# A change to a kernel

A Trainium2 kernel in raw Bass. Each change is traced through the code before it is run; then its result is given, and at the end why.

## The inputs

From the reference program:

~~~python
D_MODEL = 1024
BATCH = 1
SEQ = 1024
DEPTH = 1
HEAD_DIM = 64
N_HEADS_DIL = D_MODEL // (2 * HEAD_DIM)
N_HEADS_NA = D_MODEL // (2 * HEAD_DIM)
WIDTH_DIL = N_HEADS_DIL * HEAD_DIM
WIDTH_NA = N_HEADS_NA * HEAD_DIM
MIX_WIDTH = WIDTH_DIL + WIDTH_NA
DIL_PATTERNS = ((128, 1), (512, 4), (2048, 16))
DIL_BLOCK = 64
GRID_W = 64
NA_WIN_ROWS = 8
NA_WIN_COLS = 16
NA_Q_ROWS = 4
NA_Q_COLS = 16
NA_K_COLS = 32
N_GROUPS = 4
EXPERTS_PER_GROUP = 4
N_EXPERTS = N_GROUPS * EXPERTS_PER_GROUP
TOP_K_EXPERT = 2
D_EXPERT = 256
RMS_EPS = 1e-6
NEG_INF = -1e30
D_MIX = D_MODEL
EPS = 1e-6
GLA_HEADS = 4
GLA_DV_TOTAL = D_MIX // 2
GLA_DK_TOTAL = GLA_DV_TOTAL // 2
GLA_DK = GLA_DK_TOTAL // GLA_HEADS
GLA_DV = GLA_DV_TOTAL // GLA_HEADS
GLA_LOW_RANK = 16
GLA_GATE_NORM = 16.0
GLA_CHUNK = 64
S5_WIDTH = D_MIX // 4
S5_GROUP = 16
S5_GROUPS = S5_WIDTH // S5_GROUP
S5_STATE = 64
S5_DT_MIN = 1e-3
S5_DT_MAX = 1e-1
RG_WIDTH = D_MIX // 4
RG_HEADS = 4
RG_HEAD_DIM = RG_WIDTH // RG_HEADS
def setup_inputs(seed=0):
    out = dict(first_inputs(seed))
    for name, value in second_inputs(seed + 1).items():
        if name != "x":
            out[name + "_2"] = value
    return out
def setup_inputs(seed=0):
    import zlib
    import numpy as np
    out = dict(_drawn_inputs(seed))
    spreads = {}
    factors = {'b_group': 5.342,
     'b_router': 3.451,
     's5_lambda_re_2': 200.0,
     's5_lambda_im_2': 34.92,
     's5_log_dt_2': 30.344,
     's5_c_re_2': 21.416,
     's5_b_re_2': 8.0,
     's5_b_im_2': 8.0,
     's5_c_im_2': 8.0}
    for name, (base, spread) in spreads.items():
        noise = np.random.default_rng([zlib.crc32(name.encode()), seed]).standard_normal(out[name].shape)
        drawn = base * np.exp(spread * noise) if base else spread * noise
        out[name] = __import__('jax').numpy.asarray(drawn.astype(out[name].dtype))
    for name, factor in factors.items():
        out[name] = (out[name] * factor).astype(out[name].dtype)
    return out
~~~

## The kernel

This version passes the check below. Parts that the changes do not touch are left out, as marked.

~~~python
import concourse.bass as bass
from concourse import mybir
from contextlib import ExitStack
import numpy as np
P = 128
S = 1024
D = 1024
NT = D // P
HALF = 512
DH = 64
NH = 16
NEG = -1e30
EPS = 1e-6
SLOTS = 4
RING = 4
STRIP = 1920
NF, NI = 7 * P, 5 * P
N_EXP, N_GRP, EPG = 16, 4, 4
F_EXP = 256
NBLK = 2 * S // P + N_EXP - 1
# ... lines 21 to 26 stand in the diff
_at = 0
for _name, _n in (("norm_mix", 8), ("g_out", 8), ("norm_ffn", 8), ("norm_final", 8), ("attn_norm", 8),
                  ("gk_bias", 2), ("gla_norm", 1), ("lam_re", 8), ("lam_im", 8), ("log_dt", 8), ("s5_d", 2),
                  ("b_glu", 2), ("s5_norm", 2), ("rg_w", 8), ("rg_cb", 2), ("rg_ba", 2), ("rg_bx", 2),
                  ("rg_lam", 2), ("rg_norm", 2), ("mlp_norm", 8), ("ff_w", 3 * FF), ("ff_cb", FF), ("final_norm", 8)):
# ... lines 32 to 43 left out
def build(nc, xT, params, w_in, w_out, w_moe, w_in2, w_out2, w_up, w_down, dil_strip, na_strip, s5_b, s5_c, out):
    f32, i32, u32 = mybir.dt.float32, mybir.dt.int32, mybir.dt.uint32
    ALU, ACT, AX = mybir.AluOpType, mybir.ActivationFunctionType, mybir.AxisListType
    x_slots = nc.dram_tensor("x_slots", (NBLK * P, D), f32, kind="Internal").ap()
    y_slots = nc.dram_tensor("y_slots", (NBLK * P, D), f32, kind="Internal").ap()
    ctx = ExitStack()
    with ctx:
        def sb(name, shape, dt=f32):
# ... lines 52 to 60 stand in the diff
        s5p = sb("s5p", [P, 26, 8])
        sp4 = sb("sp4", [P, 2])
        epsc = sb("epsc", [P, 1])
        negm = sb("negm", [P, 4])
        den = sb("den", [P, 4])
# ... lines 66 to 71 stand in the diff
            return cst[:, MCOLS[name] + c:MCOLS[name] + c + n]
        ones, ident = mat("ones"), mat("ident")
        mix_ones = ones
        w_loaded = [sem(f"w_loaded{i}") for i in range(RING)]
        mm_done = sem("mm_done")
        x_loaded = [sem(f"x_loaded{i}") for i in range(4)]
        cst_loaded = sem("cst_loaded")
        strip_loaded = [sem(f"strip_loaded{i}") for i in range(2)]
        x_again = sem("x_again")
        s5_loaded = sem("s5_loaded")
        zero_set, slots_zeroed, x_scattered = sem("zero_set"), sem("slots_zeroed"), sem("x_scattered")
        expert_dma = [sem(f"expert_dma{i}") for i in range(XBUF)]
        expert_loaded, blocks_done = sem("expert_loaded"), sem("blocks_done")
        block_loaded = [sem(f"block_loaded{i}") for i in range(2)]
        y_stored = [sem(f"y_stored{i}") for i in range(3)]
        y_gathered = [sem(f"y_gathered{i}") for i in range(4)]
        member_ready, rank_read, dispatch_ready, xtm_ready = (
            sem("member_ready"), sem("rank_read"), sem("dispatch_ready"), sem("xtm_ready"))
        xT_ready, up_ready, hT_ready, y_ready, ysum_ready = (
            sem("xT_ready"), sem("up_ready"), sem("hT_ready"), sem("y_ready"), sem("ysum_ready"))
        ysum_added = sem("ysum_added")
# ... lines 93 to 98 stand in the diff
        h_ready = sem("h_ready")
        gdiff_ready, gexp_done, tdiff_ready, texp_done = (
            sem("gdiff_ready"), sem("gexp_done"), sem("tdiff_ready"), sem("texp_done"))
        silu_ready = sem("silu_ready")
        in2_ready = sem("in2_ready")
        qz_ready, onep_ready, s5v_ready, pool_link, s5c_ready = (sem(n) for n in ("qz_ready", "onep_ready", "s5v_ready", "pool_link", "s5c_ready"))
        conv_ready, gates_ready, tanh_ready, root_ready, ggate_ready, rg_ready = (
            sem("conv_ready"), sem("gates_ready"), sem("tanh_ready"), sem("root_ready"), sem("ggate_ready"), sem("rg_ready"))
        s5b_ready, s5bT_ready, s5x_ready, s5y_ready, s5g_ready, s5s_ready, s5_ready = (
            sem("s5b_ready"), sem("s5bT_ready"), sem("s5x_ready"), sem("s5y_ready"), sem("s5g_ready"), sem("s5s_ready"), sem("s5_ready"))
        s5in_ready, gk_biased, gexps_used, decay_ready, gk_abs, gk_exp, gk_ln, bc_ready, gexps, gprods, klT_ready, state_ready, intra_ready, o_ready, gsilu, gla_ready = (
            sem(n) for n in ("s5in_ready", "gk_biased", "gexps_used", "decay_ready", "gk_abs", "gk_exp", "gk_ln", "bc_ready", "gexps", "gprods", "klT_ready", "state_ready",
                             "intra_ready", "o_ready", "gsilu", "gla_ready"))
        conv0_ready, conv1_ready, gelu_ready, ffact_ready = (
            sem("conv0_ready"), sem("conv1_ready"), sem("gelu_ready"), sem("ffact_ready"))
        dve_link, act_link = sem("dve_link"), sem("act_link")
# ... lines 115 to 125 stand in the diff
            return at[0] - k
        norms = []
        sq_base = [0]
# ... lines 129 to 144 stand in the diff
        use_s, use_t, use_o = {}, {}, {}
        for t in range(NU + LAG_O):
            if t < NU:
                use_s[t] = take(1)
            if 0 <= t - LAG_T < NU:
# ... lines 150 to 157 stand in the diff
        P_XTM = take(8)
        P_RANK = take(1)
        use_x, use_g, use_y, use_h = {}, {}, {}, {}
        for t in range(NBLK + 2):
            for lag, of in ((0, use_x), (1, use_g), (2, use_y), (1, use_h)):
                if 0 <= t - lag < NBLK:
                    of[t - lag] = take(1)
        P_YSUM = take(8)
# ... lines 166 to 186 left out
        P_KLT = take(2)
        P_KV = take(8)
        P_SC = take(4)
        P_O = []
        n_gla = []
        for h in range(4):
# ... lines 193 to 201 stand in the diff
        for u in range(NU):
            emptied[use_s[u]], emptied[use_t[u]], emptied[use_o[u]] = (scores_ready, u + 1), (pT_ready, u + 1), (heads_done, u + 1)
        emptied[P_ROUTE], emptied[P_RANK] = (gdiff_ready, 1), (rank_read, 1)
        for b in range(NBLK):
            emptied[use_x[b]], emptied[use_g[b]] = (xT_ready, b + 1), (up_ready, b + 1)
            emptied[use_h[b]], emptied[use_y[b]] = (hT_ready, b + 1), (y_ready, b + 1)
        for m in range(8):
            emptied[P_OUT + m] = (h_ready, m + 1)
# ... lines 210 to 216 stand in the diff
        for m in range(19):
            emptied[MAIN[m]] = (in2_ready, m + 1)
        for m in range(2):
            emptied[P_S5T + m] = (s5bT_ready, m + 1)
            emptied[P_GLU + m] = (s5s_ready, m + 1)
            emptied[P_GK + m] = (gk_biased, m + 1)
            emptied[P_KLT + m] = (klT_ready, m + 1)
        for m in range(4):
            emptied[P_RG[m]] = (gates_ready, m + 1)
# ... lines 226 to 236 stand in the diff
            return W[:, p0:p0 + 2, :]
        EC, ES, TA, TB = [Wp[19], Wp[21]], [Wp[20], Wp[22]], Wp[23], Wp[24]
# ... lines 239 to 245 stand in the diff
              "w2": (368, 8), "t4": (376, 32), "v4b": (408, 32), "c4": (440, 32), "tm": (472, 8), "gs": (480, 8),
              "t5": (488, 32), "nblk": (520, 16), "ends": (536, 16), "start": (552, 16), "fe": (568, NBLK), "fq": (600, NBLK),
              "s1": (640, 128), "s2": (768, 128), "member": (896, 128), "p1": (1024, 8), "p2": (1032, 8),
              "p1i": (1040, 8), "p2i": (1048, 8), "wait_i": (1056, NBLK), "page_i": (1088, NBLK), "ends_i": (1120, 16),
              "tot": (1152, 128), "base": (1280, 144), "cmp": (1424, 16 * NBLK), "ntok": (1936, 16)}
        routing = W[:, 8:10, :].rearrange("p a b -> p (a b)")
# ... lines 252 to 260 left out
        xw = W[:, 13:13 + XBUF * XPG, :].rearrange("p a b -> p (a b)")
        YG = [Wp[13 + i] for i in range(4)]
        @block.sync
        def _(sp):
            def experts():
                for e in range(N_EXP):
                    if e == 0:
                        sp.wait_ge(mm_done, done(use_o[NU - 1]))
                        sp.wait_ge(heads_done, NU)
                    if e == 2:
                        sp.wait_ge(mm_done, done(P_RANK - 1))
                    if e >= XBUF:
                        if e == XBUF:
                            sp.wait_ge(dispatch_ready, 1)
                        sp.wait_ge(blocks_done, sp.value_load(R("ends_i")[0:1, e - XBUF:e - XBUF + 1].bitcast(i32), min_val=1, max_val=NBLK + 1))
                    sp.dma_start(xw[:, (e % XBUF) * XPG * S:(e % XBUF + 1) * XPG * S], w_moe[e]).then_inc(expert_dma[e % XBUF], 16)
                    if e >= 1:
                        sp.wait_ge(expert_dma[(e - 1) % XBUF], 16 * ((e - 1) // XBUF + 1))
                        sp.sem_inc(expert_loaded, 1)
                sp.wait_ge(expert_dma[(N_EXP - 1) % XBUF], 16 * ((N_EXP - 1) // XBUF + 1))
                sp.sem_inc(expert_loaded, 1)
            for i in range(4):
                sp.dma_start(hT[:, 2 * i:2 * i + 2, :], xT[:, 2 * i:2 * i + 2, :]).then_inc(x_loaded[i], 16)
                if i == 0:
                    sp.dma_start(cst[:], params).then_inc(cst_loaded, 16)
            for u, src in enumerate(units):
# ... lines 287 to 298 stand in the diff
            sp.wait_ge(out_stored, 16 * NT)
        STRIPS = [hT[:, 0:2, :].rearrange("p a b -> p (a b)")[:, 0:STRIP],
                  hT[:, 2:4, :].rearrange("p a b -> p (a b)")[:, 0:STRIP]]
        SB = [hT[:, 4, :], hT[:, 5, :], W[:, 24, :]]
        PT = [hT[:, 6, :], hT[:, 7, :]]
# ... lines 304 to 329 stand in the diff
                for name in ("p1i", "p2i"):
                    pool.indirect_dma_start(x_slots, bass.IndirectOffsetOnAxis(ap=R(name)[:, tt:tt + 1].bitcast(u32), axis=0),
                                            Wp[tt], None, bounds_check=NBLK * P - 1, oob_is_err=True).then_inc(x_scattered, 16)
            pool.wait_ge(x_scattered, 16 * 2 * NT)
            for b in range(NBLK):
                if b >= 2:
                    pool.wait_ge(mm_done, done(use_x[b - 2]))
                pool.dma_start(XB[b % 2], x_slots[b * P:(b + 1) * P, :]).then_inc(block_loaded[b % 2], 16)
            for i in range(3):
                pool.wait_ge(y_stored[i], 16 * ((NBLK - i + 2) // 3))
            pool.wait_ge(mm_done, done(use_y[NBLK - 1]))
            for tt in range(NT):
                for r, name in enumerate(("p1i", "p2i")):
# ... lines 343 to 345 left out
                    pool.indirect_dma_start(YG[k], None, y_slots, bass.IndirectOffsetOnAxis(ap=R(name)[:, tt:tt + 1].bitcast(u32), axis=0),
                                            bounds_check=NBLK * P - 1, oob_is_err=True).then_inc(y_gathered[k], 16)
            pool.wait_ge(ysum_ready, NT)
            pool.dma_start(W[:, 10:12, :], s5_b).then_inc(s5_loaded, 16)
            pool.dma_start(Wp[18][:, 0:512], s5_c).then_inc(s5_loaded, 16)
            links = [0]
            def link(ins):
                links[0] += 1
                ins.then_inc(pool_link, 1)
                pool.wait_ge(pool_link, links[0])
            for j in range(8):
# ... lines 357 to 361 left out
                link(pool.tensor_tensor(QB, vr, es, ALU.mult))
                pool.tensor_tensor(vr, vr, ec, ALU.mult)
# ... lines 364 to 369 stand in the diff
                if n >= SLOTS:
                    pe.wait_ge(*emptied[n - SLOTS])
                return PS[n % SLOTS]
            def unit(u):
                pe.wait_ge(w_loaded[u % RING], 16 * (u // RING + 1))
                return ring[:, u % RING, :]
            def column_tile(u, n, rhs, kt=NT):
                ps, w = slot(n), unit(u)
                for half in range(2):
                    for k in range(kt):
                        mm = pe.matmul(ps[:, half * HALF:(half + 1) * HALF], w[:, k * P:(k + 1) * P],
# ... lines 381 to 386 stand in the diff
                    for k in range(NT):
                        mm = pe.matmul(ps[:, tt * P:(tt + 1) * P], lhs[k][:, tt * P:(tt + 1) * P],
                                       w[:, k * P:(k + 1) * P], start=(k == 0), stop=(k == NT - 1))
                mm.then_inc(mm_done, 1)
            def norm(c):
                ps = slot(c["use"])
                for t in range(c["tiles"]):
                    pe.wait_ge(sq_ready, c["sq0"] + t + 1)
                    for half in range(2):
                        mm = pe.matmul(ps[:, half * HALF:(half + 1) * HALF], ones,
                                       c["scratch"][t % 2][:, half * HALF:(half + 1) * HALF],
                                       start=(t == 0), stop=(t == c["tiles"] - 1))
# ... lines 399 to 415 stand in the diff
                                   k[:, c0:c1], start=True, stop=True)
                mm.then_inc(mm_done, 1)
# ... lines 418 to 433 left out
            pe.wait_ge(qkv_ready, 24)
            for t in range(NU + LAG_O):
                if t < NU:
                    scores(t)
                if 0 <= t - LAG_T < NU:
                    turn(t - LAG_T)
                if 0 <= t - LAG_O < NU:
# ... lines 441 to 449 stand in the diff
            for tt in range(NT):
                for k in range(NT):
                    mm = pe.matmul(ps[:, tt * 20:(tt + 1) * 20], Bp[k][:, tt * P:(tt + 1) * P],
# ... lines 453 to 462 left out
            pe.matmul(ps[:, HALF:HALF + P], ones, R("member"), start=True, stop=True).then_inc(mm_done, 1)
# ... lines 464 to 506 left out
            pe.wait_ge(normed, n_att2["index"] + 1)
# ... lines 508 to 607 left out
            for h in range(4):
# ... lines 609 to 612 left out
                for tt in range(NT):
                    o = ps[:, tt * P:(tt + 1) * P]
                    mm = pe.matmul(o, vv[:, tt, h * P:(h + 1) * P], Mp[h][:, tt * P:(tt + 1) * P], start=True, stop=False)
                    for c in range(2):
# ... lines 617 to 619 left out
                        mm = pe.matmul(ps[:, n * CH:(n + 1) * CH], states[m][r0:r0 + DH, n, :],
                                       Wp[PG_Q + m][r0:r0 + DH, n * CH:(n + 1) * CH], start=False, stop=(c == 1))
                mm.then_inc(mm_done, 1)
                norm(n_gla[h])
            pe.wait_ge(gla_ready, 4)
# ... lines 625 to 646 stand in the diff
            links = [0]
            def link(ins):
                links[0] += 1
                ins.then_inc(act_link, 1)
                act.wait_ge(act_link, links[0])
            def norm(c, gate=None):
                for t in range(c["tiles"]):
                    if gate is not None:
                        gate(t)
                    if c["sq0"] + t >= 2:
# ... lines 657 to 671 stand in the diff
                act.wait_ge(mm_done, done(n))
                ps = PS[n % SLOTS]
                if m < 16:
                    dst, src = Wp[m], ps[:, :]
                else:
                    dst = W[:, 16:24, (m - 16) * P:(m - 15) * P]
                    src = ps[:, :].rearrange("p (a b) -> p a b", a=NT)
                act.activation(dst, src, ACT.Copy, scale=DH ** -0.5 if m < 8 else 1.0).then_inc(qkv_ready, 1)
# ... lines 680 to 684 left out
                               accum_out=den[:, u % 4:u % 4 + 1]).then_inc(exp_done, 1)
            def copy_pT(u):
# ... lines 687 to 694 stand in the diff
            for t in range(NU + LAG_T):
                if t < NU:
                    expo(t)
                if t >= LAG_T:
                    copy_pT(t - LAG_T)
            def heads_gate(t):
# ... lines 701 to 706 stand in the diff
            act.wait_ge(gdiff_ready, 1)
            act.activation(R("gd"), R("gd"), ACT.Exp).then_inc(gexp_done, 1)
            act.wait_ge(tdiff_ready, 1)
            act.activation(R("d1"), R("d1"), ACT.Exp).then_inc(texp_done, 1)
            for tt in range(NT):
                act.wait_ge(mm_done, done(P_XTM + tt))
                act.activation(Wp[tt], PS[(P_XTM + tt) % SLOTS][:, :], ACT.Copy).then_inc(xtm_ready, 1)
            act.wait_ge(x_scattered, 16 * 2 * NT)
            def block_xT(b):
# ... lines 716 to 718 left out
                act.activation(XT[b % 2], PS[use_x[b] % SLOTS][:, :], ACT.Copy).then_inc(xT_ready, 1)
            def block_silu(b):
# ... lines 721 to 723 left out
                act.activation(SG[b % 2], PS[use_g[b] % SLOTS][:, 0:F_EXP], ACT.Silu).then_inc(silu_ready, 1)
# ... lines 725 to 734 left out
            def fin1_gate(t):
                act.wait_ge(normed, n_fin1["index"] + 1)
            norm(n_att2, fin1_gate)
            act.wait_ge(normed, n_att2["index"] + 1)
# ... lines 739 to 742 left out
            def take_out(count=1):
                for _ in range(count):
# ... lines 745 to 748 left out
                    if m < 14:
                        dst, src = dsts[m], ps[:, :]
                    elif m < 18:
                        dst, src = vdst[:, :, (m - 14) * P:(m - 13) * P], ps[:, :].rearrange("p (a b) -> p a b", a=NT)
                    else:
                        dst, src = Bp[0][0:16, :], ps[0:16, :]
                    act.activation(dst, src, ACT.Copy, scale=DH ** -0.5 if m in (6, 7) else 1.0).then_inc(in2_ready, 1)
            take_out(6)
            for c in range(2):
                act.wait_ge(mm_done, done(P_S5T + c))
                act.activation(BT[c], PS[(P_S5T + c) % SLOTS][:, :], ACT.Copy).then_inc(s5bT_ready, 1)
# ... lines 760 to 781 left out
            for c in range(2):
                n = P_GLU + c
                act.wait_ge(mm_done, done(n))
                act.activation(Wp[22 - c], PS[n % SLOTS][:, :], ACT.Sigmoid, bias=par("b_glu", c)).then_inc(s5s_ready, 1)
# ... lines 786 to 805 left out
            for m in range(2):
                n = P_KLT + m
                act.wait_ge(mm_done, done(n))
                act.activation(Wp[21 + m], PS[n % SLOTS][:, :], ACT.Copy).then_inc(klT_ready, 1)
            for h in range(4):
                act.activation(Wp[PG_G + h], Wp[PG_G + h], ACT.Silu).then_inc(gsilu, 1)
            for h in range(4):
# ... lines 813 to 816 left out
                act.activation(n_gla[h]["src"][0], PS[n % SLOTS][:, :], ACT.Copy).then_inc(o_ready, 1)
                act.wait_ge(o_ready, h + 1)
                norm(n_gla[h])
# ... lines 820 to 827 stand in the diff
                act.activation(Wp[22 + j % 3], PS[n % SLOTS][:, :], ACT.Identity, bias=par("ff_cb", j),
# ... lines 829 to 836 stand in the diff
            links = [0]
            def link(ins):
                links[0] += 1
                ins.then_inc(dve_link, 1)
                dve.wait_ge(dve_link, links[0])
            def norm(c, last=None):
                r = c["scratch"][2]
                dve.wait_ge(std_ready, c["index"] + 1)
# ... lines 845 to 850 stand in the diff
                        ins.then_inc(last, 1)
                if last is None:
# ... lines 853 to 859 stand in the diff
                return small[:, free.pop(0), :]
            def ts(out, a, s1, s2, op0, op1=ALU.bypass):
                if s2 is None:
# ... lines 863 to 867 left out
            def tt_(out, a, b, op, signal=None):
                ins = dve.tensor_tensor(out, a, b, op)
                if signal is None:
                    link(ins)
                else:
                    ins.then_inc(signal, 1)
# ... lines 874 to 1004 left out
            def head_out(u):
# ... lines 1006 to 1009 left out
                dve.tensor_copy(Bp[h // 2][r0:r0 + DH, i * P:(i + 1) * P], PS[n % SLOTS][0:DH, 0:P]).then_inc(heads_done, 1)
# ... lines 1011 to 1019 left out
            def add_to_h(n0, base):
                for m in range(8):
                    dve.wait_ge(mm_done, done(n0 + m))
                    dve.tensor_tensor(Hp[m], PS[(n0 + m) % SLOTS][:, :], Hp[m], ALU.add).then_inc(h_ready, 1)
# ... lines 1024 to 1036 left out
            dve.tensor_tensor(v3("gd", 4), g4, bc("gm", 4), ALU.subtract).then_inc(gdiff_ready, 1)
# ... lines 1038 to 1053 left out
            dve.tensor_tensor(R("d1"), R("m2"), R("m1"), ALU.subtract).then_inc(tdiff_ready, 1)
# ... lines 1055 to 1072 left out
            base = R("base")
# ... lines 1074 to 1104 left out
            dve.sem_inc(blocks_done, 1)
            dve.wait_ge(x_scattered, 16 * 2 * NT)
            def block_up(b):
# ... lines 1108 to 1110 left out
                dve.tensor_tensor(HA[b % 2], PS[use_g[b] % SLOTS][:, F_EXP:2 * F_EXP], SG[b % 2], ALU.mult).then_inc(up_ready, 1)
            def block_hT(b):
# ... lines 1113 to 1115 left out
                dve.tensor_copy(HAT[b % 2], PS[use_h[b] % SLOTS][:, 0:F_EXP]).then_inc(hT_ready, 1)
            def block_y(b):
                dve.wait_ge(mm_done, done(use_y[b]))
                dve.sem_inc(blocks_done, 1)
                if b >= 3:
                    dve.wait_ge(y_stored[b % 3], 16 * (b // 3))
                dve.tensor_copy(YB[b % 3], PS[use_y[b] % SLOTS][:, :]).then_inc(y_ready, 1)
# ... lines 1123 to 1126 left out
            for tt in range(NT):
# ... lines 1128 to 1135 left out
                cols = hT[:, :, tt * P:(tt + 1) * P]
# ... lines 1137 to 1142 left out
            for j in range(8):
                cols = slice(j * P, (j + 1) * P)
# ... lines 1145 to 1147 left out
            for j in range(8):
                cols = slice(j * P, (j + 1) * P)
# ... lines 1150 to 1156 left out
            for c in range(2):
# ... lines 1158 to 1160 left out
                for s_ in range(1, 4):
                    ins = dve.scalar_tensor_tensor(out=y[:, s_:S], in0=x[:, 0:S - s_], scalar=par("rg_w", 2 * (3 - s_) + c),
# ... lines 1163 to 1165 left out
                    else:
                        ins.then_inc(conv_ready, 1)
# ... lines 1168 to 1187 left out
            def s5_out(j):
                r = slice(32 * (j % 4), 32 * (j % 4) + 32)
                dve.wait_ge(mm_done, done(P_CX[j]))
                dve.tensor_tensor(YS[j // 4][r, :], PS[P_CX[j] % SLOTS][r, :], YS[j // 4][r, :], ALU.add).then_inc(s5y_ready, 1)
            for j in range(8):
# ... lines 1193 to 1219 left out
                dve.tensor_tensor_scan(vi, rr.to_broadcast([P, S]), vi, 0.0, ALU.mult, ALU.add).then_inc(s5v_ready, 1)
# ... lines 1221 to 1250 left out
            dve.tensor_tensor(chunks(ex), b3, mid, ALU.subtract).then_inc(bc_ready, 1)
            dve.wait_ge(gexps, 1)
            link(dve.tensor_tensor(pair(4), q, ex, ALU.mult))
            dve.tensor_tensor(chunks(ex), mid, b3, ALU.subtract).then_inc(gexps_used, 1)
            dve.wait_ge(gexps, 2)
            link(dve.tensor_tensor(pair(19), k, ex, ALU.mult))
            dve.tensor_tensor(chunks(ex), end, b3, ALU.subtract).then_inc(gexps_used, 1)
# ... lines 1258 to 1287 left out
            for h in range(4):
# ... lines 1289 to 1293 left out
                for tt_ in range(NT):
                    cols = slice(tt_ * P, (tt_ + 1) * P)
                    last = dve.copy_predicated(Mp[h][:, cols], causal, PS[n % SLOTS][:, cols])
                last.then_inc(intra_ready, 1)
            for h in range(4):
                norm_c = n_gla[h]
                norm(norm_c)
                dve.wait_ge(gsilu, h + 1)
# ... lines 1302 to 1320 stand in the diff
    ad = np.abs(d)
    count = ((ad <= 64).astype(int) + ((d % 4 == 0) & (ad <= 256)) + (d % 16 == 0))
    base = np.where(count > 0, np.log(np.maximum(count, 1)), NEG)
    slopes = 2.0 ** -np.arange(1, 9)
    return np.stack([np.where(count > 0, base - s * ad, NEG) for s in slopes]).astype(np.float32)
# ... lines 1326 to 1336 left out
    return np.ascontiguousarray(np.concatenate([full, inner], axis=2))
# ... lines 1338 to 1340 left out
def pack(i):
    f = np.float32
    def tiles(v):
# ... lines 1344 to 1346 left out
    def put(name, a, cols=PCOLS):
        a = np.asarray(a, f)
        cst[:a.shape[0], cols[name]:cols[name] + a.shape[1]] = a
    put("norm_mix", tiles(i["norm_mix_g"][0]))
    put("g_out", np.concatenate([tiles(i["g_out_dil"][0]), tiles(i["g_out_na"][0])], 1))
    put("norm_ffn", tiles(i["norm_ffn_g"][0]))
# ... lines 1353 to 1368 left out
    put("mlp_norm", tiles(i["mlp_norm_2"][0]))
# ... lines 1370 to 1393 left out
    cols = {"dil": [w[:, 512 * n:512 * (n + 1)] for n in range(3)], "na": [w[:, 1536 + 512 * n:1536 + 512 * (n + 1)] for n in range(3)]}
    w_in = column_units(np.concatenate([cols["dil"][0], cols["na"][0], cols["dil"][1], cols["na"][1], cols["dil"][2], cols["na"][2]], 1))
    gate, up = (np.asarray(i[n][0]).reshape(N_EXP, NT, P, F_EXP) for n in ("w_gate", "w_up"))
    gu = np.concatenate([gate, up], 3).transpose(0, 2, 1, 3).reshape(N_EXP, P, 4 * S)
    dn = np.asarray(i["w_down"][0]).reshape(N_EXP, 2, P, D).transpose(0, 2, 1, 3).reshape(N_EXP, P, 2 * S)
    moe = np.concatenate([gu, dn], 2)
    w_in2 = column_units(np.concatenate([w2[:, 1808:2064], w2[:, 2064:2320], w2[:, 1552:1808], w2[:, 0:512], w2[:, 1024:1536], w2[:, 512:1024]], 1))
# ... lines 1401 to 1407 stand in the diff
        for n, part in enumerate(("re", "im")):
            bm[r:r + 64, n, j, c0:c0 + 16] = i[f"s5_b_{part}_2"][0][g]
            cm[r:r + 64, n, j, (g % 2) * 16:(g % 2) * 16 + 16] = i[f"s5_c_{part}_2"][0][g].T
    return {
        "xT": np.ascontiguousarray(x.T.reshape(NT, P, S).transpose(1, 0, 2)),
# ... lines 1413 to 1428 left out
~~~

## The check

Each version is built for the chip and then run in the instruction-level simulator with its race detector on. The run must end, and the outputs must be finite and agree with the reference within bounds. A version can fail by a data race, a semaphore race, a deadlock, NaN or inf, wrong values, a read of memory that it has not written, or a refusal by the build. The simulator fills memory that was never written with NaN and refuses most reads of bytes that still belong to an earlier tile. The race detector takes semaphore waits and drains, with what follows from them, as order. Queue order serves between TensorE's matmuls and transposes, except in the row-tile case below; on another engine it does not order a compute instruction's write after an earlier compute instruction's read, whatever the distance. It also counts as data races, when nothing orders them, two engines on one PSUM bank and 32-partition quadrant, reads included; two matmuls from different row tiles of one tiling mode into one bank and quadrant; and two Pool instructions in which different Q7 cores both read or both write the same 16 partitions, the cores being counted from each operand's start partition. A wait on an engine's compute instruction covers its earlier compute instructions. Most reads of SBUF or PSUM bytes last written under another tensor's name are refused, padding included.

## Change 1, to the kernel above

~~~diff
--- before.py
+++ after.py
@@ -21,6 +21,12 @@
 XPG = 6
 XBUF = 3
 FF = 22
+FF_GROUPS = [range(0, 6), range(6, 12), range(12, 18), range(18, FF)]
+FF_KEEP = 7
+FFN_STEPS = [("up", j) for j in FF_GROUPS[0]]
+for _g in range(4):
+    _next = list(FF_GROUPS[_g + 1]) if _g < 3 else []
+    FFN_STEPS += [("up", j) for j in _next[:1]] + [("down", _g)] + [("up", j) for j in _next[1:]]
 CH = 64
 NCH = S // CH
 PCOLS = {}
@@ -52,9 +58,13 @@
             return ctx.enter_context(nc.sbuf_tensor(name, shape, dt))
         def sem(name):
             return ctx.enter_context(nc.semaphore(name))
+        f32r = mybir.dt.float32r
+        with ExitStack() as second:
+            hTr = [second.enter_context(nc.sbuf_tensor(f"hT_part{t}", [P, S], f32r)) for t in range(NT)]
+            Wr = [second.enter_context(nc.sbuf_tensor(f"work_part{t}", [P, S], f32r)) for t in range(37)]
         hT = sb("hT", [P, NT, S])
+        W = sb("work", [P, 37, S])
         ring = sb("ring", [P, RING, NT * P])
-        W = sb("work", [P, 37, S])
         bT = W[:, 29:37, :]
         cst = sb("cst", [P, NCOL])
         small = sb("small", [P, 40, 8])
@@ -66,6 +76,9 @@
         rden = sb("rden", [P, 4])
         decay = sb("decay", [P, 2, NCH])
         PS = [ctx.enter_context(nc.psum_tensor(f"ps{i}", [P, S], f32)) for i in range(SLOTS)]
+        BHI = [Wr[29 + t][:, :] for t in range(NT)]
+        WHI, WLO = [Wr[25][:, :], Wr[27][:, :]], [Wr[26][:, :], Wr[28][:, :]]
+        WHI_F = [W[:, 25, :], W[:, 27, :]]
         def par(name, c=0, n=1):
             return cst[:, PCOLS[name] + c:PCOLS[name] + c + n]
         def mat(name, c=0, n=P):
@@ -93,6 +106,9 @@
         out_stored = sem("out_stored")
         sq_ready, sq_used, std_ready, normed = sem("sq_ready"), sem("sq_used"), sem("std_ready"), sem("normed")
         eps_set = sem("eps_set")
+        whi_ready, wlo_ready = sem("whi_ready"), sem("wlo_ready")
+        xn_ready, xhi_ready, xlo_ready = sem("xn_ready"), sem("xhi_ready"), sem("xlo_ready")
+        prod_ready, ffhi_ready = sem("prod_ready"), sem("ffhi_ready")
         qkv_ready = sem("qkv_ready")
         scores_ready, exp_done, probs_ready, pT_ready, heads_done = (
             sem("scores_ready"), sem("exp_done"), sem("probs_ready"), sem("pT_ready"), sem("heads_done"))
@@ -115,11 +131,16 @@
         final_ready = sem("final_ready")
         units = [w_in[n] for n in range(24)] + [w_out[n] for n in range(8)]
         units += [w_in2[n] for n in range(18)] + [w_out2[n] for n in range(8)]
-        units += [w_up[n] for n in range(2 * FF)] + [w_down[n] for n in range(24)]
+        for what, i in FFN_STEPS:
+            if what == "up":
+                units += [w_up[2 * i], w_up[2 * i + 1]]
+            else:
+                units += [w_down[8 * i + m, :, 0:len(FF_GROUPS[i]) * P] for m in range(8)]
         U_IN, U_OUT, U_IN2 = 0, 24, 32
         U_OUT2 = U_IN2 + 18
         U_UP = U_OUT2 + 8
-        U_DOWN = U_UP + 2 * FF
+        split_units = list(range(0, U_IN2)) + list(range(U_UP, len(units)))
+        split_of = {u: n for n, u in enumerate(split_units)}
         at = [0]
         def take(k):
             at[0] += k
@@ -129,16 +150,20 @@
         emptied = {}
         def done(n):
             return n + 1 - sum(c["use"] < n for c in norms)
-        def add_norm(src, gain, dst, scratch, tiles, use):
+        split_base = [0]
+        def add_norm(src, gain, dst, scratch, tiles, use, parts=None, shared_root=True):
             norms.append(dict(src=src, gain=gain, dst=dst, scratch=scratch, tiles=tiles, use=use, sq0=sq_base[0],
-                              index=len(norms)))
+                              index=len(norms), parts=parts, xn0=split_base[0], shared_root=shared_root))
+            if parts:
+                split_base[0] += tiles
             sq_base[0] += tiles
             emptied[use] = (std_ready, len(norms))
             return norms[-1]
         Hp = [hT[:, t, :] for t in range(NT)]
         Bp = [bT[:, t, :] for t in range(NT)]
         Wp = [W[:, t, :] for t in range(29)]
-        n_mix = add_norm(Hp, "norm_mix", Bp, Wp[22:25], 8, take(1))
+        n_mix = add_norm(Hp, "norm_mix", [Wp[20], Wp[21]] * 4, Wp[22:25], 8, take(1),
+                         parts=(BHI, [hTr[t][:, :] for t in range(NT)], Bp))
         U_QKV = take(24)
         LAG_T, LAG_O = 2, 3
         NU = NH * NT
@@ -150,8 +175,10 @@
                 use_t[t - LAG_T] = take(1)
             if 0 <= t - LAG_O < NU:
                 use_o[t - LAG_O] = take(1)
-        n_dil = add_norm(Bp[0:4], "g_out", Bp[0:4], Wp[16:19], 4, take(1))
-        n_na = add_norm(Bp[4:8], "g_out", Bp[4:8], Wp[19:22], 4, take(1))
+        YHI, YLO, YHI_F = ([Wr[t][:, :] for t in range(8)], [Wr[8 + t][:, :] for t in range(8)], Wp[0:8])
+        n_dil = add_norm(Bp[0:4], "g_out", Bp[0:4], Wp[16:19], 4, take(1), parts=(YHI[0:4], YLO[0:4], YHI_F[0:4]))
+        n_na = add_norm(Bp[4:8], "g_out", Bp[4:8], Wp[19:22], 4, take(1), parts=(YHI[4:8], YLO[4:8], YHI_F[4:8]),
+                        shared_root=False)
         P_OUT = take(8)
         n_ffn = add_norm(Hp, "norm_ffn", Bp, Wp[10:13], 8, take(1))
         P_ROUTE = take(1)
@@ -193,9 +220,18 @@
             P_O.append(take(1))
             n_gla.append(add_norm([Wp[4 + h] if h < 2 else Wp[17 + h]], "gla_norm", [Bp[h]], [Wp[8 + 13 * (h % 2)], None, Wp[9]], 1, take(1)))
         P_OUT2 = take(8)
-        n_mlp = add_norm(Hp, "mlp_norm", Bp, Wp[22:25], 8, take(1))
-        P_UP = take(2 * FF)
-        P_DOWN = take(8)
+        XLO = [Wr[t][:, :] for t in range(8)]
+        n_mlp = add_norm(Hp, "mlp_norm", [Wp[20], Wp[21]] * 4, Wp[22:25], 8, take(1), parts=(BHI, XLO, Bp))
+        P_UP, P_DOWN = {}, {}
+        for what, i in FFN_STEPS:
+            if what == "up":
+                P_UP[i] = take(2)
+            else:
+                P_DOWN[i] = take(8)
+        group_of = {j: g for g, group in enumerate(FF_GROUPS) for j in group}
+        FHI = [Wr[8 + i][:, :] for i in range(FF_KEEP)]
+        FHI_F = [Wp[8 + i] for i in range(FF_KEEP)]
+        FLO = [Wr[8 + FF_KEEP + i][:, :] for i in range(FF_KEEP)]
         n_fin2 = add_norm(Hp, "final_norm", Hp, Wp[22:25], 8, take(1))
         for m in range(24):
             emptied[U_QKV + m] = (qkv_ready, m + 1)
@@ -210,7 +246,8 @@
             emptied[P_XTM + m] = (xtm_ready, m + 1)
             emptied[P_YSUM + m] = (ysum_ready, m + 1)
             emptied[P_OUT2 + m] = (h_ready, 8 + m + 1)
-            emptied[P_DOWN + m] = (h_ready, 16 + m + 1)
+            for g in range(4):
+                emptied[P_DOWN[g] + m] = (h_ready, 16 + 8 * g + m + 1)
             emptied[P_KV + m] = (state_ready, m + 1)
             emptied[P_BU[m]] = emptied[P_BU[m] + 1] = (s5in_ready, m + 1)
             emptied[P_CX[m]] = (s5y_ready, m + 1)
@@ -226,11 +263,13 @@
             emptied[P_SC + m] = (intra_ready, m + 1)
             emptied[P_O[m]] = (o_ready, m + 1)
         for j in range(FF):
-            emptied[P_UP + 2 * j] = (conv1_ready, j + 1)
-            emptied[P_UP + 2 * j + 1] = (ffact_ready, j + 1)
+            emptied[P_UP[j]] = (conv1_ready, j + 1)
+            emptied[P_UP[j] + 1] = (prod_ready, j + 1)
         unit_use = [U_QKV + m for m in range(24)] + [P_OUT + m for m in range(8)]
         unit_use += MAIN[0:18]
-        unit_use += [P_OUT2 + m for m in range(8)] + [P_UP + j for j in range(2 * FF)] + [P_DOWN + j // 3 for j in range(24)]
+        unit_use += [P_OUT2 + m for m in range(8)]
+        for what, i in FFN_STEPS:
+            unit_use += [P_UP[i], P_UP[i] + 1] if what == "up" else [P_DOWN[i] + m for m in range(8)]
         Mp = Wp[25:29]
         PG_U, PG_RX, PG_RG, PG_Q, PG_K, PG_V, PG_G = 0, 2, 4, 6, 8, 10, 14
         def pair(p0):
@@ -239,7 +278,6 @@
         VR, VI, QA, QB = [Wp[25], Wp[10]], [Wp[26], Wp[11]], Wp[12], Wp[13]
         BT, YS = [Wp[27], Wp[28]], [Wp[4], Wp[5]]
         cmat = Wp[18][:, 0:512].rearrange("p (c j n) -> p c j n", c=2, j=8)
-        QZ = [Wp[25], Wp[26]]
         block = ctx.enter_context(nc.Block())
         RV = {"L": (0, 160), "gd": (160, 32), "oh": (192, 32), "gm": (224, 8), "gw": (232, 8), "v4": (240, 32),
               "o1": (272, 32), "o2": (304, 32), "m1": (336, 8), "m2": (344, 8), "d1": (352, 8), "w1": (360, 8),
@@ -287,12 +325,14 @@
                 if u == U_OUT:
                     sp.wait_ge(zero_set, 1)
                     for b in range(NBLK):
-                        sp.dma_start(x_slots[b * P:(b + 1) * P, :], hT[:, 7, :]).then_inc(slots_zeroed, 16)
+                        sp.dma_start(x_slots[b * P:(b + 1) * P, :], Wp[28]).then_inc(slots_zeroed, 16)
                 if u == U_IN2 + RING:
                     experts()
-                if u >= RING:
+                if u >= RING and u - RING in split_of:
+                    sp.wait_ge(wlo_ready, split_of[u - RING] + 1)
+                elif u >= RING:
                     sp.wait_ge(mm_done, done(unit_use[u - RING]))
-                sp.dma_start(ring[:, u % RING, :], src).then_inc(w_loaded[u % RING], 16)
+                sp.dma_start(ring[:, u % RING, 0:src.shape[-1]], src).then_inc(w_loaded[u % RING], 16)
             for t in range(NT):
                 sp.wait_ge(final_ready, t + 1)
                 sp.dma_start(out[:, t, :], hT[:, t, :]).then_inc(out_stored, 16)
@@ -304,26 +344,34 @@
         @block.gpsimd
         def _(pool):
             pool.memset(epsc[:], EPS).then_inc(eps_set, 1)
-            pool.wait_ge(normed, n_mix["index"] + 1)
-            pool.memset(QZ[0][DH:P, :], 0.0)
-            pool.memset(QZ[1][0:DH, :], 0.0)
+            def split(n):
+                u = split_units[n]
+                cols = units[u].shape[-1]
+                pool.wait_ge(w_loaded[u % RING], 16 * (u // RING + 1))
+                if n >= 2:
+                    pool.wait_ge(mm_done, done(unit_use[split_units[n - 2]]))
+                w = ring[:, u % RING, 0:cols]
+                pool.tensor_copy(WHI[n % 2][:, 0:cols], w).then_inc(whi_ready, 1)
+                pool.wait_ge(whi_ready, n + 1)
+                pool.tensor_tensor(WLO[n % 2][:, 0:cols], w, WHI_F[n % 2][:, 0:cols], ALU.subtract).then_inc(wlo_ready, 1)
+            for n in range(24):
+                split(n)
+            pool.wait_ge(mm_done, done(U_QKV + 23))
+            pool.memset(Wp[28], 0.0).then_inc(zero_set, 1)
             for h in range(NH):
-                r = slice((h % 2) * DH, (h % 2 + 1) * DH)
-                if h == 0:
-                    pool.wait_ge(qkv_ready, 8)
-                else:
-                    if h >= 2:
-                        pool.wait_ge(mm_done, done(use_s[NT * (h - 1) - 1]))
-                pool.tensor_copy(QZ[h % 2][r, :], Wp[h // 2][r, :]).then_inc(qz_ready, 1)
                 if h >= 2:
                     pool.wait_ge(scores_ready, NT * (h - 1))
                 if h < 8:
                     pool.dma_start(STRIPS[h % 2], dil_strip[h]).then_inc(strip_loaded[h % 2], 16)
                 else:
                     pool.dma_start(STRIPS[h % 2][:, 0:NF + NI], na_strip[h - 8]).then_inc(strip_loaded[h % 2], 16)
+            pool.wait_ge(slots_zeroed, 16 * NBLK)
+            split(24)
+            split(25)
             pool.wait_ge(heads_done, NU)
             pool.dma_start(hT[:], xT).then_inc(x_again, 16)
-            pool.wait_ge(slots_zeroed, 16 * NBLK)
+            for n in range(26, 32):
+                split(n)
             pool.wait_ge(dispatch_ready, 1)
             for tt in range(NT):
                 pool.wait_ge(xtm_ready, tt + 1)
@@ -364,6 +412,9 @@
                 link(pool.tensor_tensor(vi, vi, ec, ALU.mult))
                 pool.tensor_tensor(vr, vr, QA, ALU.subtract)
                 pool.tensor_tensor(vi, vi, QB, ALU.add).then_inc(s5x_ready, 1)
+            pool.wait_ge(mm_done, done(P_O[3]))
+            for n in range(32, len(split_units)):
+                split(n)
         @block.tensor
         def _(pe):
             def slot(n):
@@ -381,6 +432,32 @@
                                        rhs[k][:, half * HALF:(half + 1) * HALF], start=(k == 0), stop=(k == kt - 1))
                         if half == 1 and k == kt - 1:
                             mm.then_inc(mm_done, 1)
+            def parts_tile(u, n, hi, lo, ready=None, base=0):
+                ps, s = slot(n), split_of[u]
+                pe.wait_ge(wlo_ready, s + 1)
+                whi, wlo = WHI[s % 2], WLO[s % 2]
+                for half in range(2):
+                    c = slice(half * HALF, (half + 1) * HALF)
+                    for k in range(len(hi)):
+                        if ready is not None and half == 0:
+                            pe.wait_ge(ready, base + k + 1)
+                        w = slice(k * P, (k + 1) * P)
+                        pe.matmul(ps[:, c], whi[:, w], hi[k][:, c], start=(k == 0), stop=False)
+                        pe.matmul(ps[:, c], whi[:, w], lo[k][:, c], start=False, stop=False)
+                        mm = pe.matmul(ps[:, c], wlo[:, w], hi[k][:, c], start=False, stop=(k == len(hi) - 1))
+                mm.then_inc(mm_done, 1)
+            def parts_token_tile(u, n, hi, lo):
+                ps, s = slot(n), split_of[u]
+                pe.wait_ge(wlo_ready, s + 1)
+                whi, wlo = WHI[s % 2], WLO[s % 2]
+                for tt in range(NT):
+                    c = slice(tt * P, (tt + 1) * P)
+                    for k in range(NT):
+                        w = slice(k * P, (k + 1) * P)
+                        pe.matmul(ps[:, c], hi[k][:, c], whi[:, w], start=(k == 0), stop=False)
+                        pe.matmul(ps[:, c], hi[k][:, c], wlo[:, w], start=False, stop=False)
+                        mm = pe.matmul(ps[:, c], lo[k][:, c], whi[:, w], start=False, stop=(k == NT - 1))
+                mm.then_inc(mm_done, 1)
             def token_tile(u, n, lhs):
                 ps, w = slot(n), unit(u)
                 for tt in range(NT):
@@ -399,17 +476,16 @@
                     mm.then_inc(sq_used, 1)
             pe.wait_ge(cst_loaded, 16)
             norm(n_mix)
-            pe.wait_ge(normed, n_mix["index"] + 1)
             for m in range(16):
-                column_tile(U_IN + m, U_QKV + m, Bp)
+                parts_tile(U_IN + m, U_QKV + m, *n_mix["parts"][0:2], xlo_ready if m == 0 else None, n_mix["xn0"])
             for m in range(16, 24):
-                token_tile(U_IN + m, U_QKV + m, Bp)
+                parts_token_tile(U_IN + m, U_QKV + m, *n_mix["parts"][0:2])
             def scores(u):
                 h, i = u // NT, u % NT
                 k0, k1 = key_tiles(h, i)
                 ps = slot(use_s[u])
-                q, k = QZ[h % 2], Wp[8 + h // 2]
-                pe.wait_ge(qz_ready, h + 1)
+                r = slice((h % 2) * DH, (h % 2 + 1) * DH)
+                q, k = Wp[h // 2][r, :], Wp[8 + h // 2][r, :]
                 for c0 in range(k0 * P, k1 * P, HALF):
                     c1 = min(c0 + HALF, k1 * P)
                     mm = pe.matmul(ps[:, c0 - k0 * P:c1 - k0 * P], q[:, i * P:(i + 1) * P],
@@ -441,9 +517,8 @@
                     mix(t - LAG_O)
             norm(n_dil)
             norm(n_na)
-            pe.wait_ge(normed, n_na["index"] + 1)
             for m in range(8):
-                column_tile(U_OUT + m, P_OUT + m, Bp)
+                parts_tile(U_OUT + m, P_OUT + m, YHI, YLO, xlo_ready if m == 0 else None, n_dil["xn0"])
             norm(n_ffn)
             pe.wait_ge(normed, n_ffn["index"] + 1)
             ps = slot(P_ROUTE)
@@ -625,22 +700,18 @@
             for m in range(8):
                 column_tile(U_OUT2 + m, P_OUT2 + m, Bp)
             norm(n_mlp)
-            pe.wait_ge(normed, n_mlp["index"] + 1)
-            for j in range(2 * FF):
-                column_tile(U_UP + j, P_UP + j, Bp)
-            pe.wait_ge(ffact_ready, FF)
-            for m in range(8):
-                ps = slot(P_DOWN + m)
-                for half in range(2):
-                    for c in range(3):
-                        if half == 0:
-                            unit(U_DOWN + 3 * m + c)
-                        w = ring[:, (U_DOWN + 3 * m + c) % RING, :]
-                        for k in range(8 if c < 2 else 6):
-                            kk = 8 * c + k
-                            mm = pe.matmul(ps[:, half * HALF:(half + 1) * HALF], w[:, k * P:(k + 1) * P],
-                                           Wp[kk][:, half * HALF:(half + 1) * HALF], start=(kk == 0), stop=(kk == FF - 1))
-                mm.then_inc(mm_done, 1)
+            u = U_UP
+            for what, i in FFN_STEPS:
+                if what == "up":
+                    for n in range(2):
+                        parts_tile(u + n, P_UP[i] + n, BHI, XLO, xlo_ready if u + n == U_UP else None, n_mlp["xn0"])
+                    u += 2
+                else:
+                    group = FF_GROUPS[i]
+                    hi, lo = [FHI[j % FF_KEEP] for j in group], [FLO[j % FF_KEEP] for j in group]
+                    for m in range(8):
+                        parts_tile(u + m, P_DOWN[i] + m, hi, lo, ffact_ready if m == 0 else None, group[0])
+                    u += 8
             norm(n_fin2)
         @block.scalar
         def _(act):
@@ -657,15 +728,20 @@
                         act.wait_ge(sq_used, c["sq0"] + t - 1)
                     act.activation(c["scratch"][t % 2], c["src"][t], ACT.Square).then_inc(sq_ready, 1)
                 act.wait_ge(sq_used, c["sq0"] + c["tiles"])
-                if c["index"]:
+                if c["index"] and c["shared_root"]:
                     act.wait_ge(normed, c["index"])
                 act.activation(c["scratch"][2], PS[c["use"] % SLOTS][:, :], ACT.Sqrt, bias=epsc[:],
                                scale=1.0 / (P * c["tiles"])).then_inc(std_ready, 1)
+            def norm_parts(c):
+                for t in range(c["tiles"]):
+                    act.wait_ge(xn_ready, c["xn0"] + t + 1)
+                    act.activation(c["parts"][0][t], c["dst"][t], ACT.Copy).then_inc(xhi_ready, 1)
             act.wait_ge(eps_set, 1)
             def x_gate(t):
                 if t % 2 == 0:
                     act.wait_ge(x_loaded[t // 2], 16)
             norm(n_mix, x_gate)
+            norm_parts(n_mix)
             act.wait_ge(normed, 1)
             for m in range(24):
                 n = U_QKV + m
@@ -687,8 +763,6 @@
                 k0, k1 = key_tiles(u // NT, u % NT)
                 n = use_t[u]
                 act.wait_ge(mm_done, done(n))
-                if u == 1:
-                    act.wait_ge(slots_zeroed, 16 * NBLK)
                 if u >= 2:
                     act.wait_ge(mm_done, done(use_o[u - 2]))
                 act.activation(PT[u % 2][:, 0:(k1 - k0) * P], PS[n % SLOTS][:, 0:(k1 - k0) * P], ACT.Copy).then_inc(pT_ready, 1)
@@ -701,6 +775,8 @@
                 act.wait_ge(heads_done, NU)
             norm(n_dil, heads_gate)
             norm(n_na, heads_gate)
+            norm_parts(n_dil)
+            norm_parts(n_na)
             def h_gate(t):
                 act.wait_ge(h_ready, t + 1)
             norm(n_ffn, h_gate)
@@ -820,8 +896,9 @@
             def out2_gate(t):
                 act.wait_ge(h_ready, 8 + t + 1)
             norm(n_mlp, out2_gate)
+            norm_parts(n_mlp)
             for j in range(FF):
-                n = P_UP + 2 * j
+                n = P_UP[j]
                 act.wait_ge(mm_done, done(n))
                 if j >= 3:
                     act.wait_ge(ffact_ready, j - 2)
@@ -829,8 +906,12 @@
                                scale=par("ff_w", 2 * FF + j)).then_inc(conv0_ready, 1)
                 act.wait_ge(conv1_ready, j + 1)
                 act.activation(Wp[22 + j % 3], Wp[22 + j % 3], ACT.Gelu_apprx_tanh).then_inc(gelu_ready, 1)
+                act.wait_ge(prod_ready, j + 1)
+                if j >= FF_KEEP:
+                    act.wait_ge(mm_done, done(P_DOWN[group_of[j - FF_KEEP]] + 7))
+                act.activation(FHI[j % FF_KEEP], Wp[22 + j % 3], ACT.Copy).then_inc(ffhi_ready, 1)
             def down_gate(t):
-                act.wait_ge(h_ready, 16 + t + 1)
+                act.wait_ge(h_ready, 16 + 8 * 3 + t + 1)
             norm(n_fin2, down_gate)
         @block.vector
         def _(dve):
@@ -845,6 +926,20 @@
                 link(dve.reciprocal(r, r))
                 for t in range(c["tiles"]):
                     g = par(c["gain"], t + (4 if c is n_na else 0))
+                    if c["parts"]:
+                        n = c["xn0"] + t
+                        dve.scalar_tensor_tensor(out=c["dst"][t], in0=c["src"][t], scalar=g, in1=r,
+                                                 op0=ALU.mult, op1=ALU.mult).then_inc(xn_ready, 1)
+                        dve.wait_ge(xn_ready, n + 1)
+                        dve.wait_ge(xhi_ready, n + 1)
+                        ins = dve.tensor_tensor(c["parts"][1][t], c["dst"][t], c["parts"][2][t], ALU.subtract)
+                        if t < c["tiles"] - 1:
+                            ins.then_inc(xlo_ready, 1)
+                            continue
+                        ins.then_inc(xlo_ready, 1)
+                        dve.wait_ge(xlo_ready, n + 1)
+                        dve.sem_inc(normed, 1)
+                        return
                     ins = dve.scalar_tensor_tensor(out=c["dst"][t], in0=c["src"][t], scalar=g, in1=r,
                                                    op0=ALU.mult, op1=ALU.mult)
                     if last is not None:
@@ -853,7 +948,6 @@
                     ins.then_inc(normed, 1)
                     dve.wait_ge(normed, c["index"] + 1)
             norm(n_mix)
-            dve.memset(hT[:, 7, :], 0.0).then_inc(zero_set, 1)
             dve.wait_ge(cst_loaded, 16)
             free = list(range(40))
             def tmp():
@@ -1302,19 +1396,23 @@
                 dve.tensor_tensor(Bp[h], Bp[h], Wp[PG_G + h], ALU.mult).then_inc(gla_ready, 1)
             add_to_h(P_OUT2, 8)
             norm(n_mlp)
-            for j in range(FF):
-                n = P_UP + 2 * j
+            for what, i in FFN_STEPS:
+                if what == "down":
+                    add_to_h(P_DOWN[i], 16 + 8 * i)
+                    continue
+                j, n = i, P_UP[i]
                 y, x = Wp[22 + j % 3], PS[n % SLOTS]
                 dve.wait_ge(conv0_ready, j + 1)
                 link(dve.scalar_tensor_tensor(out=y[:, 1:S], in0=x[:, 0:S - 1], scalar=par("ff_w", FF + j), in1=y[:, 1:S],
                                               op0=ALU.mult, op1=ALU.add))
                 dve.scalar_tensor_tensor(out=y[:, 2:S], in0=x[:, 0:S - 2], scalar=par("ff_w", j), in1=y[:, 2:S],
                                          op0=ALU.mult, op1=ALU.add).then_inc(conv1_ready, 1)
-                dve.wait_ge(conv1_ready, j + 1)
                 dve.wait_ge(gelu_ready, j + 1)
                 dve.wait_ge(mm_done, done(n + 1))
-                dve.tensor_tensor(Wp[j], PS[(n + 1) % SLOTS][:, :], y, ALU.mult).then_inc(ffact_ready, 1)
-            add_to_h(P_DOWN, 16)
+                dve.tensor_tensor(y, PS[(n + 1) % SLOTS][:, :], y, ALU.mult).then_inc(prod_ready, 1)
+                dve.wait_ge(prod_ready, j + 1)
+                dve.wait_ge(ffhi_ready, j + 1)
+                dve.tensor_tensor(FLO[j % FF_KEEP], y, FHI_F[j % FF_KEEP], ALU.subtract).then_inc(ffact_ready, 1)
             norm(n_fin2, final_ready)
 def dilated_strips():
     d = np.arange(STRIP)[None, :] - 896 - np.arange(P)[:, None]
@@ -1401,7 +1499,7 @@
     up_u = column_units(i["w_up_2"][0])
     w_up = np.stack([up_u[j // 2 + (j % 2) * FF] for j in range(2 * FF)])
     down = column_units(np.concatenate([i["w_down_2"][0], np.zeros((2 * P, D), f)], 0))
-    w_down = np.ascontiguousarray(down.reshape(8, P, 3, NT * P).transpose(0, 2, 1, 3).reshape(24, P, NT * P))
+    w_down = np.ascontiguousarray(down.reshape(8, P, 4, 6 * P).transpose(2, 0, 1, 3).reshape(32, P, 6 * P))
     bm, cm = np.zeros((P, 2, 8, P), f), np.zeros((P, 2, 8, 32), f)
     for g in range(16):
         r, j, c0 = (g % 2) * 64, g // 2, (g % 8) * 16
~~~

### Trace

1. Hunks in order.
 - FF_GROUPS, FF_KEEP and FFN_STEPS are added, to interleave up and down units.
 - `hTr` (8 tensors) and `Wr` (37 tensors) are allocated as f32r in `second`, which closes. `hT` and then `W` follow it, so W moves ahead of `ring`.
 - BHI, WHI, WLO are names in Wr; WHI_F is in W. Seven semaphores are added.
 - Units, `split_units` and `add_norm` gain the parts.
 - n_mix, n_dil, n_na and n_mlp write hi and lo parts. P_UP and P_DOWN become dicts.
 - The `emptied` and `unit_use` tables follow. QZ goes.
 - Sync zeroes x_slots from Wp[28] and frees ring slots on `wlo_ready`.
 - Pool gains `split(n)`. PE gains `parts_tile` and `parts_token_tile`, and scores use 64 partitions.
 - ACT gains `norm_parts` and the FHI copy. DVE gains the lo subtraction.
 - Host `w_down` becomes 32 units of 768 columns.

2. Addresses of the two sets of names. Each part is [P, 1024] of 4 bytes, 4096 bytes per partition. 8 + 37 parts are 45 × 4096 = 184320 bytes. They are released when `with ExitStack() as second:` ends, before `hT` (32768 bytes) and `W` (151552 bytes) are placed. The order was evidently meant to put hT_part{t} on hT[:, t, :] and work_part{t} on W[:, t, :]. The permanent data has the same total as before, so no space grows. The hi and hi_f names make sense only with this overlap.

3. Pool split(0), first trip. u = 0, cols = 1024, waits `w_loaded[0] >= 16`; n < 2, so no other wait. `pool.tensor_copy(WHI[0][:, 0:cols], w)` writes the bytes under the name work_part25. `pool.wait_ge(whi_ready, 1)` orders the next instruction. Then `pool.tensor_tensor(WLO[0]..., w, WHI_F[0][:, 0:cols], ALU.subtract)` reads `W[:, 25, :]`, the name work. Who writes tensor work at index 25 before this read? Nobody printed: Pool's only earlier writes are epsc and work_part25. If the placement overlaps as intended, these are bytes last written under another tensor's name, which the check refuses. If it did not overlap, `work` at index 25 would be unwritten memory. Both readings end in a refused or NaN read. Order is not at issue here; the name is.

4. Is it confined to Pool? DVE in n_mix: ACT writes `c["parts"][0][t]` = BHI[t] = work_part(29+t), then DVE reads `c["parts"][2][t]` = Bp[t], which is work. The same crossing occurs with YHI against YHI_F and FHI against FHI_F. It is systematic.

5. Does PE also cross names? WHI, WLO, BHI, hTr, YHI, YLO are all written and read under part names. No crossing there.

6. Pool buffer turns. n = 2 overwrites work_part25, last read by PE for unit 0 and by Pool's subtraction. `pool.wait_ge(mm_done, done(unit_use[0]))` covers PE; PE itself waited `wlo_ready >= 1`, so Pool's read is covered too. Ring slot 0 is refilled at u = 4 on `wlo_ready >= 1`, after both Pool reads. This closes.

7. n_mix on DVE. dst alternates Wp[20], Wp[21]. At t = 2 Wp[20] is rewritten; ACT's copy of t = 0 was awaited by `xhi_ready`, and the DVE subtraction of t = 0 precedes the t = 1 product, which `xn_ready` awaited. hTr[t] overwrites Hp[t] after the product that read it. `normed` rises only after the last `xlo_ready`. No fault.

8. Wp[28] as zero source. Pool waits `mm_done` for U_QKV + 23, the last reader of WLO[1]; sync waits `zero_set`; split(25) comes after `slots_zeroed` reaches 16·NBLK. The strips go into hT after the same mm_done wait, so PE has finished hTr. ACT's removed wait on `slots_zeroed` guarded hT[:, 7, :], no longer the source. Closed.

9. Scores on 64 rows. Even heads use partitions 0–63, odd heads 64–127. Could u = 7 and u = 8 meet in one bank from different row tiles? They take different slots, and a slot's reuse waits for `scores_ready`, which follows completion of the earlier matmul. Closed.

10. P_OUT and n_ffn scratch. YLO = work parts 8 to 15; `parts_tile(U_OUT + m, ...)` reads all eight for each m. n_ffn still has scratch Wp[10:13]. ACT's `h_gate(0)` waits only `h_ready >= 1`, which DVE gives after P_OUT + 0. ACT then squares into Wp[10], and at `h_ready >= 2` into Wp[11], while PE reads YLO[2] and YLO[3] for P_OUT + 1 to 7. No wait joins them; the `normed` wait comes later, before Sqrt. Had step 3 been accepted, this is a data race of ACT's write against PE's reads.

11. FFN. PE order is up 0–5, up 6, down 0, up 7–11, up 12, down 1. ACT at j = 7 waits P_DOWN[0] + 7, issued before up 7; at j = 13 it waits down 1, issued before up 13. down 0 with m = 2 needs conv1_ready 7, which DVE gives before turning to down 0. j = 21 ends in group 3 with 4 units, 512 columns; the host pads 2816 rows to 3072 = 4 × 768. `h_ready` reaches 16 + 32 = 48, and down_gate asks 40 + t + 1. No cycle. The dropped conv1 wait is covered by `gelu_ready`, whose producer waited for it.

12. n_mlp. BHI overwrites Bp only after all P_OUT2 reached h_ready. Splits from 32 start after P_O[3], the last printed reader of Mp. Closed.

13. Weighing. The crossing of names in step 3 is met on every schedule, at the first weight unit, before any attention work. The race of step 10 comes much later, at the output projection. The forecast is a refused read, with the race as the alternative if the aliased names are tolerated.

Verdict before the run: it reads memory that it has not written, or goes out of bounds (chance of passing: 6 in 100).

### Result

The version read memory that it had not written, or went out of bounds.

~~~text
RuntimeError: Attempt to read data for sbuf tensor work (id: 52) accessed memory that's potentially conflicting with
  - work_part25 (line 64, 
~~~

## Trying a fix

Steps 3 and 4 found it: `WHI_F` reads `work`, id 52; `work_part25` is `WHI[0]`, allocated at line 64, where the message is cut. Each hi part needs an f32 view under its own name. Step 10's race and expert 0's DMA over `YLO[5:8]` are also closed.

~~~diff
--- before.py
+++ after.py
@@ -79,5 +79,6 @@
         BHI = [Wr[29 + t][:, :] for t in range(NT)]
         WHI, WLO = [Wr[25][:, :], Wr[27][:, :]], [Wr[26][:, :], Wr[28][:, :]]
-        WHI_F = [W[:, 25, :], W[:, 27, :]]
+        WHI_F = [p.bitcast(f32) for p in WHI]
+        BHI_F = [p.bitcast(f32) for p in BHI]
         def par(name, c=0, n=1):
             return cst[:, PCOLS[name] + c:PCOLS[name] + c + n]
@@ -164,5 +165,5 @@
         Wp = [W[:, t, :] for t in range(29)]
         n_mix = add_norm(Hp, "norm_mix", [Wp[20], Wp[21]] * 4, Wp[22:25], 8, take(1),
-                         parts=(BHI, [hTr[t][:, :] for t in range(NT)], Bp))
+                         parts=(BHI, [hTr[t][:, :] for t in range(NT)], BHI_F))
         U_QKV = take(24)
         LAG_T, LAG_O = 2, 3
@@ -176,5 +177,6 @@
             if 0 <= t - LAG_O < NU:
                 use_o[t - LAG_O] = take(1)
-        YHI, YLO, YHI_F = ([Wr[t][:, :] for t in range(8)], [Wr[8 + t][:, :] for t in range(8)], Wp[0:8])
+        YHI, YLO = [Wr[t][:, :] for t in range(8)], [Wr[8 + t][:, :] for t in range(8)]
+        YHI_F = [p.bitcast(f32) for p in YHI]
         n_dil = add_norm(Bp[0:4], "g_out", Bp[0:4], Wp[16:19], 4, take(1), parts=(YHI[0:4], YLO[0:4], YHI_F[0:4]))
         n_na = add_norm(Bp[4:8], "g_out", Bp[4:8], Wp[19:22], 4, take(1), parts=(YHI[4:8], YLO[4:8], YHI_F[4:8]),
@@ -222,5 +224,5 @@
         P_OUT2 = take(8)
         XLO = [Wr[t][:, :] for t in range(8)]
-        n_mlp = add_norm(Hp, "mlp_norm", [Wp[20], Wp[21]] * 4, Wp[22:25], 8, take(1), parts=(BHI, XLO, Bp))
+        n_mlp = add_norm(Hp, "mlp_norm", [Wp[20], Wp[21]] * 4, Wp[22:25], 8, take(1), parts=(BHI, XLO, BHI_F))
         P_UP, P_DOWN = {}, {}
         for what, i in FFN_STEPS:
@@ -231,5 +233,5 @@
         group_of = {j: g for g, group in enumerate(FF_GROUPS) for j in group}
         FHI = [Wr[8 + i][:, :] for i in range(FF_KEEP)]
-        FHI_F = [Wp[8 + i] for i in range(FF_KEEP)]
+        FHI_F = [p.bitcast(f32) for p in FHI]
         FLO = [Wr[8 + FF_KEEP + i][:, :] for i in range(FF_KEEP)]
         n_fin2 = add_norm(Hp, "final_norm", Hp, Wp[22:25], 8, take(1))
@@ -304,5 +306,5 @@
                 for e in range(N_EXP):
                     if e == 0:
-                        sp.wait_ge(mm_done, done(use_o[NU - 1]))
+                        sp.wait_ge(mm_done, done(P_OUT + 7))
                         sp.wait_ge(heads_done, NU)
                     if e == 2:
@@ -778,4 +780,5 @@
             norm_parts(n_dil)
             norm_parts(n_na)
+            act.wait_ge(mm_done, done(P_OUT + 7))
             def h_gate(t):
                 act.wait_ge(h_ready, t + 1)
~~~

All four families of hi parts are now read under the names that wrote them, and no space is added. Split 31 waits only for `P_OUT + 5`, so expert 0 needed its own wait. The two waits on `P_OUT + 7` need only work already issued, since DVE empties those slots, so no cycle is seen. A further name crossing in left-out lines remains the main risk; passing is likelier than not. Chance of passing: 73 in 100.

The patched version passed the check.

The pass confirms the name crossing and that the patched version meets the check; it was not run on a chip. The f32 views change no bytes or order, while the two waits change order. No run tested ACT's wait alone. The first two Squares for `n_ffn` give up their overlap with P_OUT; other scratch indices could also be tried. Split 31 does not wait "only" for `P_OUT + 5`: it also waits on `w_loaded` and `whi_ready`, but neither covers a later output tile.

## Why change 1 failed

The rule that decides the case is the check's own: most reads of SBUF or PSUM bytes must go through the tensor name that last wrote them. It comes from the stated check, not from a skill page. For this fault only the checker objects; a chip would read the same bytes (not run). The semaphore waits already ordered the reads. The refused read is itself new; before the change, the printed allocations put no second set of names over this memory, so reads through `W` had nothing to cross.

The trace in hindsight. Steps 3 and 4 hold: the first decides the failure, and the second lists the sibling crossings. Step 10's race is real by the printed lines, though no run showed it; in the patched version ACT waits for all of P_OUT before it squares for `n_ffn`. The trace missed a second race: `experts()` could begin once `wlo_ready` reached 32, which did not cover the last two P_OUT tiles, and expert 0's load covers part of YLO. Before the change, sync's own wait for unit 35 covered P_OUT + 7. The message names `work` and `work_part25` as conflicting, which settles the placement that steps 2 and 3 left open.

To carry over. When a change allocates a second set of tensors over the same bytes, check for each read that it uses the name of the last writer. Then check every scratch buffer and DMA destination that overlaps the new operands against the last read of those operands.
